# A change to a kernel

A Trainium2 kernel in raw Bass. Each change is traced through the code before it is run; then its result is given, and at the end why.

## The inputs

From the reference program:

~~~python
D_MODEL = 1024
BATCH = 1
SEQ = 2048
DEPTH = 1
CHUNK = 64
ROPE_THETA = 10000.0
EPS = 1e-6
NEG_INF = -1e30
ATT_HEAD_DIM = 64
ATT_WIDTH = D_MODEL // 2
ATT_HEADS = ATT_WIDTH // ATT_HEAD_DIM
ATT_KV_HEADS = ATT_HEADS // 4
ATT_GROUP = ATT_HEADS // ATT_KV_HEADS
KV_WIDTH = ATT_KV_HEADS * ATT_HEAD_DIM
WINDOW = 128
WINDOW_CHUNKS = WINDOW // CHUNK
WIN_KEYS = WINDOW_CHUNKS * CHUNK
HGRN_WIDTH = D_MODEL - ATT_WIDTH
HGRN_EXPAND = 128
HGRN_HEADS = HGRN_WIDTH // HGRN_EXPAND
HGRN_HEAD_K = HGRN_EXPAND
HGRN_HEAD_V = HGRN_WIDTH // HGRN_HEADS
D_MIX = ATT_WIDTH + HGRN_WIDTH
_IN_SIZES = (ATT_WIDTH, KV_WIDTH, KV_WIDTH, ATT_WIDTH,
             HGRN_WIDTH, HGRN_WIDTH, HGRN_WIDTH, HGRN_WIDTH)
P_IN = int(sum(_IN_SIZES))
SPLIT_POINTS = tuple(int(v) for v in np.cumsum(_IN_SIZES)[:-1])
kernel_name = "hybrid_swa_sink_hgrn2_block"
_drawn_inputs = setup_inputs
def setup_inputs(seed: int = 0) -> dict:
    key = jax.random.key(seed)
    ks = jax.random.split(key, 8)
    x = jax.random.normal(ks[0], (BATCH, SEQ, D_MODEL), jnp.float32)
    w_norm_pre = 1.0 + 0.01 * jax.random.normal(ks[1], (DEPTH, D_MODEL), jnp.float32)
    w_in = jax.random.normal(ks[2], (DEPTH, D_MODEL, P_IN), jnp.float32) * D_MODEL ** -0.5
    attn_sinks = 0.5 * jax.random.normal(ks[3], (DEPTH, ATT_HEADS), jnp.float32)
    hgrn_lb = 0.1 * jax.random.normal(ks[4], (DEPTH + 1, HGRN_WIDTH), jnp.float32)
    hgrn_norm = 1.0 + 0.01 * jax.random.normal(ks[5], (DEPTH, HGRN_HEAD_V), jnp.float32)
    w_out = jax.random.normal(ks[6], (DEPTH, D_MIX, D_MODEL), jnp.float32) * D_MIX ** -0.5
    w_norm_post = 1.0 + 0.01 * jax.random.normal(ks[7], (DEPTH, D_MODEL), jnp.float32)
    return {"x": x, "w_norm_pre": w_norm_pre, "w_in": w_in, "attn_sinks": attn_sinks,
            "hgrn_lb": hgrn_lb, "hgrn_norm": hgrn_norm, "w_out": w_out,
            "w_norm_post": w_norm_post}
def setup_inputs(seed=0):
    import zlib
    import numpy as np
    out = dict(_drawn_inputs(seed))
    spreads = {}
    factors = {'w_norm_pre': 3.397, 'attn_sinks': 64.0, 'hgrn_norm': 37.797, 'w_norm_post': 46.243}
    for name, (base, spread) in spreads.items():
        noise = np.random.default_rng([zlib.crc32(name.encode()), seed]).standard_normal(out[name].shape)
        drawn = base * np.exp(spread * noise) if base else spread * noise
        out[name] = __import__('jax').numpy.asarray(drawn.astype(out[name].dtype))
    for name, factor in factors.items():
        out[name] = (out[name] * factor).astype(out[name].dtype)
    return out
~~~

## The kernel

This version passes the check below. Parts that the changes do not touch are left out, as marked.

~~~python
import math
from contextlib import ExitStack
import numpy as np
import concourse.bass as bass
from concourse import mybir
FP32 = mybir.dt.float32
FP32R = mybir.dt.float32r
INT32 = mybir.dt.int32
ALU = mybir.AluOpType
ACT = mybir.ActivationFunctionType
AX = mybir.AxisListType
P = 128
SEQ, D_MODEL = 2048, 1024
N = 512
TILES = SEQ // N
KT = D_MODEL // P
CHUNK = 64
CHUNKS = N // CHUNK
PAIRS = N // P
HEADS = 4
QT = 4
# ... lines 22 to 25 left out
K_TILE, V_TILE = 0, 1
Q0, Z0 = 2, 2 + QT
H0 = Z0 + QT
OUT0 = H0 + 4 * HEADS
WT = OUT0 + KT
ROPE_TILES = [K_TILE] + [Q0 + j for j in range(QT)]
RAW_SLOTS = 4
RAW_SLOT = [w % RAW_SLOTS for w in range(WT)]
SPLIT_SLOT = [s for r in (4, 4, 4, 4, 4, 4, 4, 3, 3) for s in range(r)]
RAW_USES = [RAW_SLOT.count(s) for s in range(RAW_SLOTS)]
assert len(SPLIT_SLOT) == WT and OUT0 == 26
SCORES0 = Z0 + 3
# ... lines 38 to 45 stand in the diff
    return H0 + 4 * h + 1
def value(h):
    return H0 + 4 * h + 2
def gate(h):
    return H0 + 4 * h + 3
# ... lines 51 to 54 left out
FIRST_SPLIT = 2
# ... lines 56 to 58 left out
        self.sem, self.per_tile = sem, per_tile
    def start(self, engine):
        engine.sem_inc(self.sem, self.per_tile)
    def after(self, tile, i):
        assert -self.per_tile <= i < self.per_tile
        return tile * self.per_tile + (self.per_tile + i + 1)
def hybrid_block(nc, x, x_rows, weights, cos, sin, vectors, w_post, squares, out):
    ctx = ExitStack()
    with ctx:
        def sb(name, shape, dt=FP32):
            return ctx.enter_context(nc.sbuf_tensor(name, [P] + shape, dt))
        def sem(name):
            return ctx.enter_context(nc.semaphore(name))
        x_in = sb("x_in", [KT, N])
        h_hi, h_lo = sb("h_hi", [KT, N], FP32R), sb("h_lo", [KT, N], FP32R)
# ... lines 74 to 76 left out
        q_gate = sb("q_gate", [2 * QT, N])
        queries = q_gate[:, 0:QT, :].rearrange("p q n -> p (q n)").rearrange(
            "p (h c j n) -> p h c j n", h=2, c=CHUNKS, j=2)
        k_t = sb("k_t", [2, CHUNK + N])
# ... lines 81 to 87 stand in the diff
        v_r, z_r, h_mix = sb("v_r", [N]), sb("z_r", [N]), sb("h_mix", [N])
        probs = sb("probs", [2, 4, P])
        probs_t = sb("probs_t", [N])
        v_tok = sb("v_tok", [P])
        kv_tok = sb("kv_tok", [2, P])
        a_t = sb("a_t", [P])
# ... lines 94 to 100 stand in the diff
        ident = sq_in[:, 0, :]
        causal = sq_in[:, 1, :].bitcast(INT32)
        first_mask = sb("first_mask", [P])
        w_post_t = sb("w_post_t", [2, N])
        vec = sb("vec", [KT + 1 + 2 * HEADS + 4])
        w_pre, w_head = vec[:, 0:KT], vec[:, KT:KT + 1]
# ... lines 107 to 117 left out
        eps = sb("eps", [1])
        bank = [ctx.enter_context(nc.psum_tensor(f"bank{i}", [P, N], FP32)) for i in range(8)]
        score_b, probs_b, att_b, tok_b, pair_b = bank[3:]
        def acc(w):
            return bank[w % 3]
        y_bank = (score_b, bank[2], bank[0], bank[1]), (probs_b, att_b, tok_b, pair_b)
        x_first = [sem(f"x_first{k}") for k in range(0, KT, 2)]
# ... lines 125 to 128 left out
        stored = [sem(f"stored{i}") for i in range(2)]
        def count(name, per_tile):
            return Count(sem(name), per_tile)
        tile_done = count("tile_done", WT - 2)
        x_summed, y_done = count("x_summed", 1), count("y_done", 8)
# ... lines 134 to 137 left out
        gate_ln, gate_sig = (count(n, QT + HEADS) for n in ("gate_ln", "gate_sig"))
        f_ln, f_sig, f_log, f_exp, f_end = (count(n, HEADS) for n in ("f_ln", "f_sig", "f_log", "f_exp", "f_end"))
# ... lines 140 to 142 left out
        x_squared, h_hi_done = count("x_squared", KT), count("h_hi_done", KT)
        y_squared, x_rstd, y_rstd = count("y_squared", 8), count("x_rstd", 1), count("y_rstd", 4)
        act_step = count("act_step", 2 * (QT + HEADS) + 2 * HEADS + 3 * HEADS * PAIRS + 1 + 4)
        tile_read = count("tile_read", OUT0)
        roped = count("roped", len(ROPE_TILES))
        gate_arg = count("gate_arg", QT + HEADS)
        f_gate, f_scan, f_rel = (count(n, HEADS) for n in ("f_gate", "f_scan", "f_rel"))
# ... lines 150 to 167 stand in the diff
            engine.wait_ge(*loaded(w_loaded[RAW_SLOT[w]], RAW_USES[RAW_SLOT[w]], tile, w // RAW_SLOTS))
        def chunk(c, n=1):
            return slice(c * CHUNK, (c + n) * CHUNK)
# ... lines 171 to 180 left out
            return slice(p * P, (p + 1) * P)
        block = ctx.enter_context(nc.Block())
        @block.sync
# ... lines 184 to 189 stand in the diff
            def load_weights(tile, w):
                sp.wait_ge(lo_split.sem, lo_split.after(tile, before(w, RAW_SLOT)))
                sp.dma_start(w_raw[:, RAW_SLOT[w], :, :],
                             weights[w * P:(w + 1) * P, :].rearrange("p (k m) -> p k m", k=KT)).then_inc(w_loaded[RAW_SLOT[w]], 16)
            def load_residual(t, half):
                k = half * KT // 2
# ... lines 196 to 207 stand in the diff
                    if w == H0:
                        load_x(t + 1, (t + 1) % TILES)
                    if w == WT - 3:
                        load_residual(t, 0)
# ... lines 212 to 227 stand in the diff
                k, part = m // 3, m % 3
                s = SPLIT_SLOT[w]
                stationary, moving = ((w_hi, h_hi), (w_lo, h_hi), (w_hi, h_lo))[part]
                mm = pe.matmul(acc(w)[:, :], stationary[:, s, k, :], moving[:, k, :],
                               start=(m == 0), stop=(m == 3 * KT - 1), skip_group_check=True)
                if last:
                    mm.then_inc(tile_done.sem, 1)
            def out_product(half, k, b, part):
                w = OUT0 + 4 * half + k // 2
                mix, weight = ((mix_hi, w_hi), (mix_lo, w_hi), (mix_hi, w_lo))[part]
                mm = pe.matmul(y_bank[half][b][:, :], mix[:, k, b * P:(b + 1) * P],
# ... lines 239 to 243 left out
            def scores(t, c):
# ... lines 245 to 249 left out
                for b in range(4):
                    g, hp = b // 2, b % 2
                    mm = pe.matmul(score_b[:, pair(b)], queries[:, hp, c, :, :].rearrange("p j n -> p (j n)"),
                                   k_t[:, g, chunk(c, 2)], start=True, stop=True)
                mm.then_inc(scored.sem, 1)
            def turn(t, c):
# ... lines 256 to 258 left out
                for b in range(4):
                    mm = pe.transpose(probs_b[:, pair(b)], probs[:, c % 2, b, :], ident)
                mm.then_inc(turned.sem, 1)
            def weigh(t, c):
                pe.wait_ge(p_turned.sem, p_turned.after(t, c))
                for g in range(2):
                    mm = pe.matmul(att_b[64 * g:64 * g + 64, 0:2 * P], v_tok[:, 64 * g:64 * g + 64],
# ... lines 266 to 294 left out
            def between(t, w, m):
# ... lines 296 to 299 left out
                if m == 4:
                    if 0 <= c < CHUNKS:
                        scores(t, c)
                    if 1 <= c <= CHUNKS:
                        turn(t, c - 1)
                if m == 8:
                    if 1 <= g <= G:
                        pair_turn(t, g - 1)
                    if 0 <= g < G:
# ... lines 309 to 326 stand in the diff
                    if w < 3:
                        pe.wait_ge(y_read.sem, y_read.after(t, (2, 3, 1)[w] - 8))
                    else:
                        pe.wait_ge(tile_read.sem, tile_read.after(t, w - 3))
                    for m in range(3 * KT):
                        if w == 0 and m % 3 == 0:
                            pe.wait_ge(h_lo_done.sem, h_lo_done.after(t, m // 3))
# ... lines 334 to 338 left out
                for i, (k, b) in enumerate(order):
                    for part in range(3):
# ... lines 341 to 343 left out
                        if part == 0 and k == 0 and b:
                            pe.wait_ge(tile_read.sem, tile_read.after(t, OUT0 - 4 + b))
                        if part == 0 and i % 8 == 0 and k == KT - 2:
                            pe.wait_ge(mixh_lo.sem, mixh_lo.after(t, HEADS - 2))
                        mm = out_product(0, k, b, part)
                    if i % 8 == 7:
                        mm.then_inc(tile_done.sem, 1)
                pe.wait_ge(mixh_lo.sem, mixh_lo.after(t, HEADS - 1))
                for b in range(4):
                    for part in range(3):
# ... lines 354 to 361 stand in the diff
                                mm = out_product(1, k, b, part)
                    if w < 3:
                        mm.then_inc(tile_done.sem, 1)
        @block.scalar
        def _(act):
# ... lines 367 to 374 stand in the diff
            def then(tile, instruction):
                instruction.then_inc(act_step.sem, 1)
                act.wait_ge(act_step.sem, act_step.after(tile, links[0]))
                links[0] += 1
            def split_hi(tile, w):
                v = before(w, SPLIT_SLOT)
                if v % WT in (OUT0 + 3, WT - 1):
                    act.wait_ge(y_done.sem, y_done.after(tile, (3 if v % WT == OUT0 + 3 else 7) - (8 if v < 0 else 0)))
                else:
                    place = v % WT - (v % WT > OUT0 + 3)
                    act.wait_ge(tile_done.sem, tile_done.after(tile, place - (tile_done.per_tile if v < 0 else 0)))
                wait_weights(act, tile, w)
                act.activation(w_hi[:, SPLIT_SLOT[w], :, :], w_raw[:, RAW_SLOT[w], :, :], ACT.Copy).then_inc(hi_split.sem, 1)
            def log1p_exp(tile, src, dst):
# ... lines 389 to 401 stand in the diff
            def exp_scores(t, c):
                act.wait_ge(m_sub.sem, m_sub.after(t, c))
                act.activation(sink_d[:, :], sink_d[:, :], ACT.Exp, scale=SCALE)
                act.activation(probs[:, c % 2, :, :], probs[:, c % 2, :, :], ACT.Exp, scale=SCALE).then_inc(p_exp.sem, 1)
            def rstd(tile, src, dst, width, bias=eps[:, :]):
                then(tile, act.activation(dst, src, ACT.Ln, scale=1.0 / width, bias=bias))
                return act.activation(dst, dst, ACT.Exp, scale=-0.5)
            def square_x(tile, k):
                if k == 0:
                    act.wait_ge(x_loaded, tile * 16)
                else:
                    act.wait_ge(x_added.sem, x_added.after(tile, k - 2))
# ... lines 414 to 448 stand in the diff
                        act.wait_ge(o_turned.sem, o_turned.after(t, g - 2))
                        then(t, act.activation(o_tok[:, :], o, ACT.Square, accum_out=o_sq[:, :]))
                        then(t, rstd(t, o_sq[:, :], o_sq[:, :], P))
                        act.activation(o_tok[:, :], o, ACT.Copy, scale=o_sq[:, :]).then_inc(o_normed.sem, 1)
                    for k in H_PARTS.get(s, ()):
                        round_h(t + 1, k)
                    if s - 1 in ROPE_TILES:
                        r = ROPE_TILES.index(s - 1)
                        src, dst = ((f_a, f_b), (f_c, f_d))[r % 2]
                        act.wait_ge(tile_read.sem, tile_read.after(t, s - 1))
                        for b in range(4):
# ... lines 460 to 477 stand in the diff
                        act.activation(probs_t[:, :], probs_b[:, :], ACT.Copy).then_inc(p_turned.sem, 1)
                    if 0 <= g < G:
                        act.wait_ge(to_tok.sem, to_tok.after(t, g))
                        act.activation(kv_tok[:, :, :], tok_b[:, 0:2 * P], ACT.Copy).then_inc(kv_ready.sem, 1)
                    if 0 <= c < 3:
                        exp_scores(t, c)
# ... lines 484 to 490 stand in the diff
                    if 1 <= g <= G and g % PAIRS == 0:
                        head = g // PAIRS - 1
                        act.wait_ge(head_mixed.sem, head_mixed.after(t, head))
                        act.activation(mix_hi[:, QT + head, :], h_mix[:, :], ACT.Copy).then_inc(mixh_hi.sem, 1)
# ... lines 495 to 498 left out
                    if kind == 0:
                        act.wait_ge(f_gate.sem, f_gate.after(t, h))
                        act.activation(f_b[:, :], f_b[:, :], ACT.Ln).then_inc(f_log.sem, 1)
                    if kind == 1:
                        act.wait_ge(f_rel.sem, f_rel.after(t, h))
                        act.activation(decay[:, h % 2, :], g_last[:, :], ACT.Exp)
                        act.activation(f_c[:, :], f_c[:, :], ACT.Exp).then_inc(f_end.sem, 1)
                    for j in MIXA.get(s, ()):
                        act.wait_ge(gated.sem, gated.after(t, CHUNKS - 1))
# ... lines 508 to 516 stand in the diff
                for b in range(4):
                    square_y(t, 1, b)
                    if b == 0:
                        act.wait_ge(y_biased.sem, y_biased.after(t, 0))
                    act.wait_ge(y_squared.sem, y_squared.after(t, 4 + b))
                    rstd(t, y_sq[:, 4 + b:5 + b], y_scale[:, b:b + 1], D_MODEL, y_bias[:, b:b + 1]).then_inc(y_rstd.sem, 1)
                for b, cols in ((0, (0, 1)), (1, (0, 1)), (2, (0, 1)), (3, (0,)), (3, (1,))):
                    pieces = sum(2 - (i in Y_POOL) for i in range(b)) + cols[-1] + 1 - (b in Y_POOL)
                    act.wait_ge(finished.sem, finished.after(t, pieces - 1))
                    if b in Y_POOL:
                        act.wait_ge(finished_pool.sem, finished_pool.after(t, b // 2))
                    act.dma_start(out[bass.ds(t * N + b * P, P), cols[0] * N:(cols[-1] + 1) * N].rearrange("p (h n) -> p h n", n=N),
                                  q_gate[:, 2 * b + cols[0]:2 * b + cols[-1] + 1, :]).then_inc(stored[b // 2], 16)
            assert links[0] == act_step.per_tile, links[0]
# ... lines 531 to 551 stand in the diff
            dve.memset(eps[:, :], EPS)
            dve.memset(carry[:, :, :], 0.0)
            dve.memset(k_t[:, :, :], 0.0)
            dve.memset(v_t[:, 0:CHUNK], 0.0)
# ... lines 556 to 565 stand in the diff
            dve.tensor_tensor(lb_e[:, HEADS:], lb_in[:, HEADS:], lb_m[:, :], ALU.subtract).then_inc(dve_setup, 1)
            dve.wait_ge(act_setup, 1)
            dve.tensor_tensor(lb_m[:, :], lb_e[:, 0:HEADS], lb_e[:, HEADS:], ALU.add).then_inc(lb_step, 1)
# ... lines 569 to 571 left out
            dve.tensor_tensor(lb[:, :], lb_e[:, 0:HEADS], lb_m[:, :], ALU.mult).then_inc(lb_step, 1)
            dve.wait_ge(lb_step, 4)
            dve.tensor_scalar(lb_rest[:, :], lb[:, :], -1.0, 1.0, ALU.mult, ALU.add)
# ... lines 575 to 587 stand in the diff
                w = ROPE_TILES[r]
                src = (f_a, f_c)[r % 2]
                dve.wait_ge(tile_done.sem, tile_done.after(t, w))
                dve.wait_ge(k_dec_done.sem, k_dec_done.after(t, -1))
                dve.wait_ge(roped.sem, roped.after(t, r - 2))
                dve.tensor_copy(src[:, :], acc(w)[:, :]).then_inc(tile_read.sem, 1)
            def rope_turn(t, r):
# ... lines 595 to 600 stand in the diff
                if r == 0:
                    for g in range(2):
                        rows = slice(64 * g, 64 * g + 64)
                        last = dve.tensor_tensor(k_t[rows, g, CHUNK:], a[rows, :], b[rows, :], ALU.add)
                else:
                    dve.wait_ge(stored[0], t * 32 + 32)
# ... lines 607 to 618 stand in the diff
                dve.wait_ge(a_u.sem, a_u.after(t, g))
                dve.scalar_tensor_tensor(after, state, pair_decay[:, h % 2, p:p + 1], pair_b[:, P:2 * P],
                                         ALU.mult, ALU.add).then_inc(state_done.sem, 1)
# ... lines 622 to 641 left out
            def mix_pair(t, g):
# ... lines 643 to 646 left out
                dve.tensor_scalar(h_mix[:, pair(p)], pair_b[:, 3 * P:4 * P], w_head, None, ALU.mult).then_inc(mixed.sem, 1)
                if p == PAIRS - 1:
                    dve.wait_ge(mixed.sem, mixed.after(t, g))
                    dve.tensor_tensor(h_mix[:, :], h_mix[:, :], z_r[:, :], ALU.mult).then_inc(head_mixed.sem, 1)
            def copy_y(t, half, b):
                dve.wait_ge(y_squared.sem, y_squared.after(t, 4 * half + b))
                dve.tensor_tensor(q_gate[:, 2 * b + half, :], y_bank[half][b][:, :], w_post_t[:, half, :], ALU.mult).then_inc(y_read.sem, 1)
            with dve.Fori(0, TILES) as t:
# ... lines 655 to 679 stand in the diff
                        dve.wait_ge(mixh_hi.sem, mixh_hi.after(t, HEADS - 1))
                        dve.tensor_tensor(mix_lo[:, KT - 1, :], h_mix[:, :], mix_hi[:, KT - 1, :], ALU.subtract).then_inc(mixh_lo.sem, 1)
                    for k in H_PARTS.get(s, ()):
                        low_h(t + 1, k)
                    if s - 2 in ROPE_TILES:
                        rope_turn(t, ROPE_TILES.index(s - 2))
# ... lines 686 to 710 stand in the diff
                        dve.wait_ge(f_sig.sem, f_sig.after(t, h_of))
                        then(t, dve.tensor_scalar(f_b[:, :], f_a[:, :], lb_rest[:, h_of:h_of + 1], lb[:, h_of:h_of + 1],
# ... lines 713 to 719 stand in the diff
                        softmax_sums(t, c)
                    if 1 <= c <= CHUNKS:
# ... lines 722 to 728 stand in the diff
                            dve.tensor_copy(k_t[:, :, 0:CHUNK], k_t[:, :, N:])
                            dve.tensor_copy(v_t[:, 0:CHUNK], v_t[:, N:])
                    if kind == 0:
                        dve.wait_ge(f_log.sem, f_log.after(t, h_of))
                        dve.tensor_tensor_scan(f_c[:, :], reset[:, :], f_b[:, :], 0.0, ALU.mult, ALU.add).then_inc(f_scan.sem, 1)
# ... lines 734 to 737 left out
                for b in range(4):
# ... lines 739 to 742 left out
                    dve.wait_ge(y_read.sem, y_read.after(t, 4 + b))
                    for half in range(b in Y_POOL, 2):
                        y = q_gate[:, 2 * b + half, :]
                        dve.scalar_tensor_tensor(y, y, y_scale[:, b:b + 1], x_in[:, 2 * b + half, :], ALU.mult, ALU.add).then_inc(finished.sem, 1)
            assert links[0] == dve_step.per_tile, links[0]
        @block.gpsimd
        def _(pool):
# ... lines 750 to 756 stand in the diff
                pool.tensor_tensor(w_lo[:, s, :, :], w_raw[:, RAW_SLOT[w], :, :], w_hi[:, s, :, :], ALU.subtract).then_inc(lo_split.sem, 1)
            def norm_probs(t, c):
                pr = probs[:, c % 2, :, :]
                pool.wait_ge(p_inv.sem, p_inv.after(t, c))
                pool.tensor_tensor(pr, pr, s_inv[:, :].unsqueeze(2).broadcast_to([P, 4, P]), ALU.mult).then_inc(p_normed.sem, 1)
            def add_x(tile, k):
# ... lines 763 to 773 stand in the diff
                    h_of, kind = divmod(s - 1 - H0, 4) if H0 < s <= OUT0 else (0, None)
                    if kind == 2:
                        pool.wait_ge(f_exp.sem, f_exp.after(t, h_of))
                        pool.wait_ge(a_u.sem, a_u.after(t, PAIRS * h_of - 1))
                        pool.tensor_tensor(k_dec[:, :], f_a[:, :], f_b[:, :], ALU.mult).then_inc(k_dec_done.sem, 1)
# ... lines 779 to 809 left out
def weight_tiles(w_in, w_out):
    head = lambda start, j: slice(start + 64 * j, start + 64 * j + 64)
    starts = np.cumsum([0, 512, 128, 128, 512, 512, 512, 512])
    q_a, k_a, v_a, z_a, q_r, f_r, i_r, z_r = (int(v) for v in starts)
# ... lines 814 to 830 left out
def kernel(x, w_norm_pre, w_in, attn_sinks, hgrn_lb, hgrn_norm, w_out, w_norm_post):
# ... lines 832 to 838 left out
    vectors = np.concatenate([by_partition(w_norm_pre), by_partition(hgrn_norm),
# ... lines 840 to 854 left out
~~~

## The check

Each version is built for the chip and then run in the instruction-level simulator with its race detector on. The run must end, and the outputs must be finite and agree with the reference within bounds. A version can fail by a data race, a semaphore race, a deadlock, NaN or inf, wrong values, a read of memory that it has not written, or a refusal by the build. The simulator fills memory that was never written with NaN and refuses most reads of bytes that still belong to an earlier tile.

## Change 1, to the kernel above

~~~diff
--- before.py
+++ after.py
@@ -38,8 +38,8 @@
 PAIR0 = H0 + 3
 XSQ = [s for s in range(PAIR0 + 3, OUT0) if (s - 1 - H0) % 4 != 0][:KT]
 MIXA = {SCORES0 + CHUNKS + 3: (0, 1), SCORES0 + CHUNKS + 4: (2, 3)}
-XSUM = OUT0
-H_PARTS = {XSUM + 1: (0, 1, 2), XSUM + 2: (3, 4, 5), XSUM + 3: (6, 7)}
+H_PARTS = {OUT0 + 1: (0, 1, 2), OUT0 + 2: (3, 4, 5), OUT0 + 3: (6, 7)}
+XSUM = 2
 def forget(h):
     return H0 + 4 * h
 def query(h):
@@ -81,7 +81,7 @@
         v_t = sb("v_t", [CHUNK + N])
         cos_t, sin_t = sb("cos_t", [N]), sb("sin_t", [N])
         f_a, f_b, f_c, f_d = (sb(f"f_{c}", [N]) for c in "abcd")
-        g_a = sb("g_a", [N])
+        g_a, g_b = sb("g_a", [N]), sb("g_b", [N])
         q_dec = sb("q_dec", [PAIRS, 3, CHUNK])
         k_end = sb("k_end", [PAIRS, 3, CHUNK])
         k_dec = sb("k_dec", [N])
@@ -94,7 +94,7 @@
         o_tok = sb("o_tok", [P])
         carry = sb("carry", [HEADS, P])
         ring = sb("ring", [2, P])
-        x_sq, x_acc = sb("x_sq", [N]), sb("x_acc", [N])
+        x_sq, x_acc, x_scale = sb("x_sq", [N]), sb("x_acc", [N]), sb("x_scale", [N])
         reset = sb("reset", [N])
         ones = sb("ones", [P])
         sq_in = sb("sq_in", [2, P])
@@ -150,18 +150,20 @@
         a_masked, state_done, mixed = (count(n, G) for n in ("a_masked", "state_done", "mixed"))
         head_mixed = count("head_mixed", HEADS)
         m_sub, p_inv, gated = (count(n, CHUNKS) for n in ("m_sub", "p_inv", "gated"))
-        h_scaled, h_lo_done = count("h_scaled", KT), count("h_lo_done", KT)
+        h_lo_done = count("h_lo_done", KT)
+        gate_done = count("gate_done", QT + HEADS)
+        f_arg, f_d_scaled = count("f_arg", HEADS), count("f_d_scaled", HEADS)
         y_read, y_biased, finished = count("y_read", 8), count("y_biased", 1), count("finished", 8 - len(Y_POOL))
-        dve_step = count("dve_step", len(ROPE_TILES) + CHUNKS * 4 + 1 + HEADS * 2)
+        dve_step = count("dve_step", 1 + len(ROPE_TILES) + CHUNKS * 4 + 1 + HEADS * 2)
         dve_setup, lb_step = sem("dve_setup"), sem("lb_step")
-        act_setup = sem("act_setup")
+        act_setup, odd_added, vec_loaded = sem("act_setup"), sem("odd_added"), sem("vec_loaded")
         lo_split = count("lo_split", WT)
         k_dec_done, k_chunk_end, k_end_done = (count(n, HEADS) for n in ("k_dec_done", "k_chunk_end", "k_end_done"))
         p_normed = count("p_normed", CHUNKS)
         mixa_lo, mixh_lo = count("mixa_lo", QT), count("mixh_lo", HEADS)
         x_added = count("x_added", KT - 1)
         y_scaled, finished_pool = count("y_scaled", 2), count("finished_pool", 2)
-        sq_added = sem("sq_added")
+        even_added = sem("even_added")
         def loaded(sems, uses, tile, i, n=1):
             return (sems, tile * (16 * n * uses) + 16 * n * (i + 1))
         def wait_weights(engine, tile, w):
@@ -184,6 +186,7 @@
         def _(sp):
             def load_x(tile, row):
                 sp.wait_ge(h_lo_done.sem, h_lo_done.after(tile, -1))
+                sp.wait_ge(x_squared.sem, x_squared.after(tile, -1))
                 sp.wait_ge(finished.sem, finished.after(tile - 1, -1))
                 sp.wait_ge(finished_pool.sem, finished_pool.after(tile - 1, -1))
                 sp.dma_start(x_in[:, :, :], x[bass.ts(row, P), :].rearrange("p (k n) -> p k n", k=KT)).then_inc(x_loaded, 16)
@@ -196,12 +199,15 @@
                 sp.wait_ge(h_lo_done.sem, h_lo_done.after(t + 1, k + KT // 2 - 1))
                 sp.dma_start(x_in[:, k:k + KT // 2, :].rearrange("p (b h) n -> p b (h n)", h=2),
                              x_rows[bass.ds(t * N + half * 2 * P, 2 * P), :].rearrange("(b p) f -> p b f", p=P)).then_inc(res_loaded, 16)
+            for w in range(FIRST_SPLIT):
+                load_weights(0, w)
             for k in range(0, KT, 2):
                 sp.dma_start(x_in[:, k:k + 2, :], x[0:P, k * N:(k + 2) * N].rearrange("p (k n) -> p k n", n=N)).then_inc(x_first[k // 2], 16)
             with sp.Fori(0, TILES) as t:
-                for w in range(WT):
-                    load_weights(t, w)
-                    if w == 0:
+                for v in range(WT):
+                    w = (v + FIRST_SPLIT) % WT
+                    load_weights(t + (v + FIRST_SPLIT) // WT, w)
+                    if v == 0:
                         sp.wait_ge(roped.sem, roped.after(t, -1))
                         sp.dma_start(cos_t[:, :], cos[bass.ts(t, P), :]).then_inc(tables_loaded, 16)
                         sp.dma_start(sin_t[:, :], sin[bass.ts(t, P), :]).then_inc(tables_loaded, 16)
@@ -212,16 +218,15 @@
                     if w == WT - 1:
                         load_residual(t, 1)
             for w in range(FIRST_SPLIT):
-                load_weights(TILES, w)
-            for w in range(FIRST_SPLIT):
                 wait_weights(sp, TILES, w)
             sp.wait_ge(stored[0], 32 * (TILES + 1))
-            sp.wait_ge(stored[1], 48 * (TILES + 1))
+            sp.wait_ge(stored[1], 48 * TILES + 32)
         @block.tensor
         def _(pe):
             for c in (tile_done, x_summed, y_done, scored, turned, weighed, to_tok, a_u, o_done, o_turned):
                 c.start(pe)
             def sum_x(tile):
+                pe.wait_ge(y_read.sem, y_read.after(tile, -4))
                 pe.wait_ge(x_added.sem, x_added.after(tile, KT - 2))
                 pe.matmul(probs_b[:, :], ones[:, :], x_acc[:, :], start=True, stop=True).then_inc(x_summed.sem, 1)
             def products(w, m, last):
@@ -309,18 +314,14 @@
                         pair_to_tok(t, g)
                 if m == 12 and 1 <= c <= CHUNKS:
                     weigh(t, c - 1)
-                if m == 12 and w == XSUM:
-                    sum_x(t + 1)
+                if m == 0 and w == XSUM:
+                    sum_x(t)
                 if m == 16 and 0 <= g < G:
                     pair_products(t, g)
             pe.wait_ge(dve_setup, 1)
-            for k in range(0, KT, 2):
-                pe.wait_ge(sq_added, k // 2 + 1)
-                mm = pe.matmul(probs_b[:, :], ones[:, :], q_gate[:, k, :], start=(k == 0), stop=(k == KT - 2))
-            mm.then_inc(x_summed.sem, 1)
-            for i in range(5):
+            for i in range(3):
                 pe.matmul(tok_b[:, :], ones[:, :], reset[:, :], start=True, stop=True)
-            pe.wait_ge(stored[1], 48)
+            pe.wait_ge(stored[1], 32)
             with pe.Fori(0, TILES) as t:
                 for w in range(OUT0):
                     pe.wait_ge(lo_split.sem, lo_split.after(t, w))
@@ -354,8 +355,6 @@
                         mm = out_product(0, KT - 1, b, part)
                 for w in range(4):
                     pe.wait_ge(lo_split.sem, lo_split.after(t, OUT0 + 4 + w))
-                    if w == 0:
-                        pe.wait_ge(x_rstd.sem, x_rstd.after(t + 1, 0))
                     for b in range(4):
                         for k in (2 * w, 2 * w + 1):
                             for part in range(3):
@@ -367,8 +366,8 @@
             for c in (hi_split, gate_ln, gate_sig, f_ln, f_sig, f_log, f_exp, f_end, p_exp, p_turned, kv_ready,
                       o_normed, mixa_hi, mixh_hi, x_squared, h_hi_done, y_squared, x_rstd, y_rstd, act_step):
                 c.start(act)
+            act.dma_start(vec[:, :], vectors).then_inc(vec_loaded, 16)
             act.preload_act_table_set("natural_log_exp_and_others")
-            act.dma_start(vec[:, :], vectors).then_inc(stored[1], 16)
             for i in range(2):
                 act.dma_start(sq_in[:, i, :], squares[:, i * P:(i + 1) * P]).then_inc(stored[1], 16)
             links = [0]
@@ -389,13 +388,10 @@
                 then(tile, act.activation(dst, src, ACT.Abs))
                 then(tile, act.activation(dst, dst, ACT.Exp, scale=-1.0))
                 return act.activation(dst, dst, ACT.Ln, bias=1.0)
-            def gate_first(t, w, i):
-                act.wait_ge(tile_done.sem, tile_done.after(t, w))
-                if i == QT:
-                    act.wait_ge(tile_read.sem, tile_read.after(t, Z0 + QT - 1))
-                elif i:
-                    act.wait_ge(tile_read.sem, tile_read.after(t, Z0 + i - 1 if i < QT else gate(i - QT - 1)))
-                log1p_exp(t, acc(w)[:, :], g_a[:, :]).then_inc(gate_ln.sem, 1)
+            def gate_first(t, i):
+                act.wait_ge(tile_read.sem, tile_read.after(t, Z0 + i if i < QT else gate(i - QT)))
+                act.wait_ge(gate_done.sem, gate_done.after(t, i - 1))
+                log1p_exp(t, g_b[:, :], g_a[:, :]).then_inc(gate_ln.sem, 1)
             def gate_second(t, i):
                 act.wait_ge(gate_arg.sem, gate_arg.after(t, i))
                 act.activation(g_a[:, :], g_a[:, :], ACT.Exp).then_inc(gate_sig.sem, 1)
@@ -414,35 +410,36 @@
                 dst = x_acc if k == 0 else x_sq
                 act.activation(dst[:, :], x_in[:, k, :], ACT.Square).then_inc(x_squared.sem, 1)
             def round_h(tile, k):
-                act.wait_ge(h_scaled.sem, h_scaled.after(tile, k))
-                act.activation(h_hi[:, k, :], x_in[:, k, :], ACT.Copy).then_inc(h_hi_done.sem, 1)
+                act.activation(h_hi[:, k, :], x_in[:, k, :], ACT.Copy, scale=w_pre[:, k:k + 1]).then_inc(h_hi_done.sem, 1)
             def square_y(t, half, b):
                 i = 4 * half + b
                 act.wait_ge(y_done.sem, y_done.after(t, i))
                 act.wait_ge(y_squared.sem, y_squared.after(t, i - 1))
                 act.activation(f_c[:, :], y_bank[half][b][:, :], ACT.Square, accum_out=y_sq[:, i:i + 1]).then_inc(y_squared.sem, 1)
-            for k in range(KT):
-                if k % 2 == 0:
-                    act.wait_ge(x_first[k // 2], 16)
-                act.activation(q_gate[:, k, :], x_in[:, k, :], ACT.Square).then_inc(x_squared.sem, 1)
             for h in range(2):
                 act.dma_start(w_post_t[:, h, :], w_post[:, h * N:(h + 1) * N]).then_inc(stored[0], 16)
             act.wait_ge(dve_setup, 2)
             act.activation(lb_e[:, :], lb_e[:, :], ACT.Exp).then_inc(act_setup, 1)
-            split_hi(0, 0)
-            act.wait_ge(x_summed.sem, x_summed.after(0, 0))
-            act.activation(x_acc[:, :], probs_b[:, :], ACT.Ln, scale=1.0 / D_MODEL, bias=eps[:, :]).then_inc(act_setup, 1)
-            act.wait_ge(act_setup, 2)
-            act.activation(x_acc[:, :], x_acc[:, :], ACT.Exp, scale=-0.5).then_inc(x_rstd.sem, 1)
-            for k in range(KT):
+            for w in range(FIRST_SPLIT):
+                split_hi(0, w)
+            act.wait_ge(vec_loaded, 16)
+            def first_square(k):
+                act.activation(q_gate[:, k, :], x_in[:, k, :], ACT.Square).then_inc(x_squared.sem, 1)
+            for k in range(0, KT, 2):
+                act.wait_ge(x_first[k // 2], 16)
                 round_h(0, k)
-                if k == 5:
-                    split_hi(0, 1)
+                round_h(0, k + 1)
+                first_square(k)
+            for k in range(1, KT, 2):
+                first_square(k)
             with act.Fori(0, TILES) as t:
                 for s in range(WT):
                     g, c = s - PAIR0, s - SCORES0
                     h, kind = divmod(s - 1 - H0, 4) if H0 < s <= OUT0 else (0, None)
                     z = s - 1 - Z0 if 0 <= s - 1 - Z0 < QT else None
+                    if s == XSUM:
+                        act.wait_ge(x_summed.sem, x_summed.after(t, 0))
+                        rstd(t, probs_b[:, :], x_scale[:, :], D_MODEL).then_inc(x_rstd.sem, 1)
                     if 1 <= g <= G:
                         o = tok_b[:, 2 * P:3 * P]
                         act.wait_ge(o_done.sem, o_done.after(t, g - 1))
@@ -460,18 +457,16 @@
                             act.dma_start(dst[32 * b:32 * b + 32, :],
                                           src[32 * (b ^ 1):32 * (b ^ 1) + 32, :]).then_inc(swapped[r % 2], 16)
                     if z is not None:
-                        gate_first(t, s - 1, z)
+                        gate_first(t, z)
                     if kind == 0:
-                        act.wait_ge(tile_done.sem, tile_done.after(t, forget(h)))
-                        act.wait_ge(k_dec_done.sem, k_dec_done.after(t, h - 1))
-                        act.wait_ge(roped.sem, roped.after(t, QT))
-                        log1p_exp(t, acc(forget(h))[:, :], f_a[:, :]).then_inc(f_ln.sem, 1)
+                        act.wait_ge(tile_read.sem, tile_read.after(t, forget(h)))
+                        log1p_exp(t, f_b[:, :], f_a[:, :]).then_inc(f_ln.sem, 1)
                     if kind == 1:
                         act.wait_ge(f_scan.sem, f_scan.after(t, h))
                         act.activation(f_d[:, :], f_c[:, :], ACT.Exp)
                         act.activation(f_b[:, :], f_c[:, :], ACT.Exp, scale=-1.0).then_inc(f_exp.sem, 1)
                     if kind == 3:
-                        gate_first(t, gate(h), QT + h)
+                        gate_first(t, QT + h)
                     if 1 <= c <= CHUNKS:
                         act.wait_ge(turned.sem, turned.after(t, c - 1))
                         act.activation(v_tok[:, :], att_b[:, 2 * P:3 * P], ACT.Copy)
@@ -484,7 +479,7 @@
                     if z is not None:
                         gate_second(t, z)
                     if kind == 0:
-                        act.wait_ge(tile_read.sem, tile_read.after(t, forget(h)))
+                        act.wait_ge(f_arg.sem, f_arg.after(t, h))
                         act.activation(f_a[:, :], f_a[:, :], ACT.Exp).then_inc(f_sig.sem, 1)
                     if kind == 3:
                         gate_second(t, QT + h)
@@ -508,9 +503,6 @@
                         act.activation(mix_hi[:, j, :], q_gate[:, QT + j, :], ACT.Copy).then_inc(mixa_hi.sem, 1)
                     if s in XSQ:
                         square_x(t + 1, XSQ.index(s))
-                    if s == XSUM:
-                        act.wait_ge(x_summed.sem, x_summed.after(t + 1, 0))
-                        rstd(t, probs_b[:, :], x_acc[:, :], D_MODEL).then_inc(x_rstd.sem, 1)
                     if s == OUT0 + 4:
                         for b in range(4):
                             square_y(t, 0, b)
@@ -531,21 +523,17 @@
         @block.vector
         def _(dve):
             for c in (tile_read, roped, gate_arg, f_gate, f_scan, f_rel, a_masked, state_done, mixed,
-                      head_mixed, m_sub, p_inv, gated, h_scaled, h_lo_done, y_read, y_biased, finished, dve_step):
+                      head_mixed, m_sub, p_inv, gated, gate_done, f_arg, f_d_scaled, h_lo_done, y_read, y_biased, finished, dve_step):
                 c.start(dve)
             links = [0]
             def then(tile, instruction):
                 instruction.then_inc(dve_step.sem, 1)
                 dve.wait_ge(dve_step.sem, dve_step.after(tile, links[0]))
                 links[0] += 1
-            def scale_h(tile, k):
-                if k == 0:
-                    dve.wait_ge(x_rstd.sem, x_rstd.after(tile, 0))
-                dve.scalar_tensor_tensor(x_in[:, k, :], x_in[:, k, :], w_pre[:, k:k + 1], x_acc[:, :],
-                                         ALU.mult, ALU.mult).then_inc(h_scaled.sem, 1)
             def low_h(tile, k):
                 dve.wait_ge(h_hi_done.sem, h_hi_done.after(tile, k))
-                dve.tensor_tensor(h_lo[:, k, :], x_in[:, k, :], h_hi[:, k, :], ALU.subtract).then_inc(h_lo_done.sem, 1)
+                dve.scalar_tensor_tensor(h_lo[:, k, :], x_in[:, k, :], w_pre[:, k:k + 1], h_hi[:, k, :],
+                                         ALU.mult, ALU.subtract).then_inc(h_lo_done.sem, 1)
             dve.memset(ones[:, :], 1.0)
             dve.memset(reset[:, :].rearrange("p (c n) -> p c n", n=CHUNK)[:, :, 1:CHUNK], 1.0)
             dve.memset(reset[:, :].rearrange("p (c n) -> p c n", n=CHUNK)[:, :, 0:1], 0.0).then_inc(dve_setup, 1)
@@ -556,10 +544,7 @@
             dve.memset(a_t[:, :], 0.0)
             dve.memset(first_mask[:, 0:CHUNK], NEG_INF)
             dve.memset(first_mask[:, CHUNK:P], 0.0)
-            for k in range(0, KT, 2):
-                dve.wait_ge(x_squared.sem, x_squared.after(0, k + 1))
-                dve.tensor_tensor(q_gate[:, k, :], q_gate[:, k, :], q_gate[:, k + 1, :], ALU.add).then_inc(sq_added, 1)
-            dve.wait_ge(stored[1], 48)
+            dve.wait_ge(vec_loaded, 16)
             dve.tensor_tensor(lb_m[:, :], lb_in[:, 0:HEADS], lb_in[:, HEADS:], ALU.max).then_inc(lb_step, 1)
             dve.wait_ge(lb_step, 1)
             dve.tensor_tensor(lb_e[:, 0:HEADS], lb_in[:, 0:HEADS], lb_m[:, :], ALU.subtract)
@@ -575,13 +560,20 @@
             dve.tensor_scalar(sink8[:, :], sink_in, 1.0 / SCALE, None, ALU.mult)
             dve.wait_ge(hi_split.sem, hi_split.after(0, 0))
             dve.tensor_tensor(w_lo[:, 0, :, :], w_raw[:, 0, :, :], w_hi[:, 0, :, :], ALU.subtract).then_inc(lo_split.sem, 1)
-            for k in range(0, KT, 2):
-                scale_h(0, k)
-                scale_h(0, k + 1)
-                if k:
-                    dve.wait_ge(h_lo_done.sem, h_lo_done.after(0, k - 1))
+            for k in range(KT):
                 low_h(0, k)
-            low_h(0, KT - 1)
+            for i in range(QT):
+                if i < QT - 1:
+                    dve.wait_ge(x_squared.sem, x_squared.after(0, QT + 1 + i))
+                    if i:
+                        dve.wait_ge(odd_added, i)
+                    dve.tensor_tensor(x_acc[:, :], x_acc[:, :] if i else q_gate[:, 1, :], q_gate[:, 3 + 2 * i, :],
+                                      ALU.add).then_inc(odd_added, 1)
+                else:
+                    dve.wait_ge(even_added, QT - 1)
+                    dve.wait_ge(odd_added, QT - 1)
+                    dve.tensor_tensor(x_acc[:, :], x_acc[:, :], x_sq[:, :], ALU.add).then_inc(x_added.sem, x_added.per_tile)
+            dve.wait_ge(stored[1], 32)
             def per_chunk(ap):
                 return ap.rearrange("p (c n) -> p c n", n=CHUNK)
             def rope_copy(t, r):
@@ -595,6 +587,8 @@
                 a, b = ((f_a, f_b), (f_c, f_d))[r % 2]
                 if r == 0:
                     dve.wait_ge(tables_loaded, t * 32 + 32)
+                    dve.tensor_tensor(cos_t[:, :], cos_t[:, :], x_scale[:, :], ALU.mult)
+                    then(t, dve.tensor_tensor(sin_t[:, :], sin_t[:, :], x_scale[:, :], ALU.mult))
                 dve.wait_ge(*loaded(swapped[r % 2], (3, 2)[r % 2], t, r // 2, 4))
                 dve.tensor_tensor(a[:, :], a[:, :], cos_t[:, :], ALU.mult)
                 then(t, dve.tensor_tensor(b[:, :], b[:, :], sin_t[:, :], ALU.mult))
@@ -607,12 +601,16 @@
                     last = dve.tensor_tensor(queries[:, (r - 1) // 2, :, (r - 1) % 2, :], per_chunk(a[:, :]),
                                              per_chunk(b[:, :]), ALU.add)
                 last.then_inc(roped.sem, 1)
-            def gate_first(t, w, i):
+            def gate_scale(t, w, i):
+                dve.wait_ge(tile_done.sem, tile_done.after(t, w))
+                dve.wait_ge(gate_done.sem, gate_done.after(t, i - 1))
+                dve.tensor_tensor(g_b[:, :], acc(w)[:, :], x_scale[:, :], ALU.mult).then_inc(tile_read.sem, 1)
+            def gate_first(t, i):
                 dve.wait_ge(gate_ln.sem, gate_ln.after(t, i))
-                dve.scalar_tensor_tensor(g_a[:, :], acc(w)[:, :], 0.0, g_a[:, :], ALU.min, ALU.subtract).then_inc(gate_arg.sem, 1)
-            def gate_second(t, w, i, dst):
+                dve.scalar_tensor_tensor(g_a[:, :], g_b[:, :], 0.0, g_a[:, :], ALU.min, ALU.subtract).then_inc(gate_arg.sem, 1)
+            def gate_second(t, i, dst):
                 dve.wait_ge(gate_sig.sem, gate_sig.after(t, i))
-                dve.tensor_tensor(dst, acc(w)[:, :], g_a[:, :], ALU.mult).then_inc(tile_read.sem, 1)
+                dve.tensor_tensor(dst, g_b[:, :], g_a[:, :], ALU.mult).then_inc(gate_done.sem, 1)
             def carry_state(t, g):
                 h, p = divmod(g, PAIRS)
                 state, after = states(g)
@@ -655,25 +653,34 @@
                 for s in range(WT):
                     g, c = s - PAIR0, s - SCORES0
                     h_of, kind = divmod(s - 1 - H0, 4) if H0 < s <= OUT0 else (0, None)
+                    if 0 <= s - 1 - Z0 < QT:
+                        gate_scale(t, s - 1, s - 1 - Z0)
+                    if kind == 3:
+                        gate_scale(t, gate(h_of), QT + h_of)
+                    if kind == 0:
+                        dve.wait_ge(tile_done.sem, tile_done.after(t, forget(h_of)))
+                        dve.wait_ge(k_dec_done.sem, k_dec_done.after(t, h_of - 1))
+                        dve.wait_ge(roped.sem, roped.after(t, QT))
+                        dve.tensor_tensor(f_b[:, :], acc(forget(h_of))[:, :], x_scale[:, :], ALU.mult).then_inc(tile_read.sem, 1)
                     if s - 1 in ROPE_TILES:
                         rope_copy(t, ROPE_TILES.index(s - 1))
                     if s - 1 == V_TILE:
                         dve.wait_ge(tile_done.sem, tile_done.after(t, V_TILE))
-                        dve.tensor_copy(v_t[:, CHUNK:], acc(V_TILE)[:, :]).then_inc(tile_read.sem, 1)
+                        dve.wait_ge(x_rstd.sem, x_rstd.after(t, 0))
+                        dve.tensor_tensor(v_t[:, CHUNK:], acc(V_TILE)[:, :], x_scale[:, :], ALU.mult).then_inc(tile_read.sem, 1)
                     if kind == 2:
                         dve.wait_ge(tile_done.sem, tile_done.after(t, query(h_of)))
                         dve.wait_ge(o_done.sem, o_done.after(t, PAIRS * h_of - 1))
+                        dve.wait_ge(f_d_scaled.sem, f_d_scaled.after(t, h_of))
                         dve.tensor_tensor(q_dec[:, :, 0::2, :], by_pair(acc(query(h_of))[:, :]), by_pair(f_d[:, :]),
                                           ALU.mult).then_inc(tile_read.sem, 1)
                         dve.wait_ge(tile_done.sem, tile_done.after(t, value(h_of)))
-                        dve.tensor_copy(v_r[:, :], acc(value(h_of))[:, :]).then_inc(tile_read.sem, 1)
+                        dve.tensor_tensor(v_r[:, :], acc(value(h_of))[:, :], x_scale[:, :], ALU.mult).then_inc(tile_read.sem, 1)
                         dve.wait_ge(f_end.sem, f_end.after(t, h_of))
                         d = decay[:, h_of % 2, :].rearrange("p (q c) -> p q c", c=2)
                         dve.tensor_tensor(pair_decay[:, h_of % 2, :], d[:, :, 0], d[:, :, 1], ALU.mult)
                         dve.wait_ge(tile_read.sem, tile_read.after(t, query(h_of)))
                         dve.tensor_tensor(q_dec[:, :, 1, :], q_dec[:, :, 2, :], decays(h_of, 0), ALU.mult)
-                    for k in H_PARTS.get(s, ()):
-                        scale_h(t + 1, k)
                     if 1 <= g <= G and c >= CHUNKS:
                         mix_pair(t, g - 1)
                     if g == G:
@@ -686,25 +693,25 @@
                     if 0 <= c < CHUNKS:
                         softmax_first(t, c)
                     if 0 <= s - 1 - Z0 < QT:
-                        gate_first(t, s - 1, s - 1 - Z0)
+                        gate_first(t, s - 1 - Z0)
                     if kind == 0:
                         dve.wait_ge(f_ln.sem, f_ln.after(t, h_of))
-                        dve.scalar_tensor_tensor(f_a[:, :], acc(forget(h_of))[:, :], 0.0, f_a[:, :], ALU.min,
-                                                 ALU.subtract).then_inc(tile_read.sem, 1)
+                        dve.scalar_tensor_tensor(f_a[:, :], f_b[:, :], 0.0, f_a[:, :], ALU.min, ALU.subtract).then_inc(f_arg.sem, 1)
                     if kind == 1:
                         dve.wait_ge(f_exp.sem, f_exp.after(t, h_of))
                         then(t, dve.tensor_copy(g_last[:, :], per_chunk(f_c[:, :])[:, :, CHUNK - 1]))
                         dve.tensor_tensor(per_chunk(f_c[:, :]), g_last[:, :].unsqueeze(2).broadcast_to([P, CHUNKS, CHUNK]),
                                           per_chunk(f_c[:, :]), ALU.subtract).then_inc(f_rel.sem, 1)
+                        dve.tensor_tensor(f_d[:, :], f_d[:, :], x_scale[:, :], ALU.mult).then_inc(f_d_scaled.sem, 1)
                     if kind == 3:
-                        gate_first(t, gate(h_of), QT + h_of)
+                        gate_first(t, QT + h_of)
                     if 1 <= g <= G and c < CHUNKS:
                         mix_pair(t, g - 1)
                     if 0 <= c < 3:
                         softmax_sums(t, c)
                     if 0 <= s - 1 - Z0 < QT:
-                        dve.wait_ge(stored[1], t * 48 + 48)
-                        gate_second(t, s - 1, s - 1 - Z0, q_gate[:, s - 1 - Z0 + QT, :])
+                        dve.wait_ge(stored[1], t * 48 + 32)
+                        gate_second(t, s - 1 - Z0, q_gate[:, s - 1 - Z0 + QT, :])
                     if 0 <= g < G and kind == 0:
                         carry_state(t, g)
                     if kind == 0:
@@ -713,7 +720,7 @@
                                                   ALU.mult, ALU.add))
                         dve.tensor_scalar(f_a[:, :], f_b[:, :], -1.0, 1.0, ALU.mult, ALU.add).then_inc(f_gate.sem, 1)
                     if kind == 3:
-                        gate_second(t, gate(h_of), QT + h_of, z_r[:, :])
+                        gate_second(t, QT + h_of, z_r[:, :])
                     if 0 <= g < G and kind != 0:
                         carry_state(t, g)
                     if 3 <= c < CHUNKS:
@@ -722,7 +729,7 @@
                         gates = q_gate[:, QT:, chunk(c - 1)]
                         dve.wait_ge(weighed.sem, weighed.after(t, c - 1))
                         if c == 1:
-                            dve.wait_ge(tile_read.sem, tile_read.after(t, Z0 + QT - 1))
+                            dve.wait_ge(gate_done.sem, gate_done.after(t, QT - 1))
                         dve.tensor_tensor(gates, att_b[:, 0:2 * P].rearrange("p (j n) -> p j n", j=QT), gates,
                                           ALU.mult).then_inc(gated.sem, 1)
                         if c == CHUNKS:
@@ -750,7 +757,6 @@
             for c in (lo_split, k_dec_done, k_chunk_end, k_end_done, p_normed, mixa_lo, mixh_lo, x_added,
                       y_scaled, finished_pool):
                 c.start(pool)
-            x_added.start(pool)
             def split_lo(tile, w):
                 pool.wait_ge(hi_split.sem, hi_split.after(tile, w))
                 s = SPLIT_SLOT[w]
@@ -763,11 +769,12 @@
                 pool.wait_ge(x_squared.sem, x_squared.after(tile, k))
                 pool.wait_ge(x_added.sem, x_added.after(tile, k - 2))
                 pool.tensor_tensor(x_acc[:, :], x_acc[:, :], x_sq[:, :], ALU.add).then_inc(x_added.sem, 1)
-            for k in (1, 3, 5):
-                pool.wait_ge(h_hi_done.sem, h_hi_done.after(0, k))
-                pool.wait_ge(h_lo_done.sem, h_lo_done.after(0, k - 1))
-                pool.tensor_tensor(h_lo[:, k, :], x_in[:, k, :], h_hi[:, k, :], ALU.subtract).then_inc(h_lo_done.sem, 1)
             split_lo(0, 1)
+            for i in range(1, QT):
+                pool.wait_ge(x_squared.sem, x_squared.after(0, i))
+                if i > 1:
+                    pool.wait_ge(even_added, i - 1)
+                pool.tensor_tensor(x_sq[:, :], x_sq[:, :] if i > 1 else q_gate[:, 0, :], q_gate[:, 2 * i, :], ALU.add).then_inc(even_added, 1)
             with pool.Fori(0, TILES) as t:
                 for s in range(WT):
                     g, c = s - PAIR0, s - SCORES0
~~~

### Trace

1. Hunks in order.
 - XSUM becomes 2. `H_PARTS` keeps slots OUT0+1..OUT0+3.
 - Buffers `g_b` and `x_scale` are added.
 - Counts: `h_scaled` goes; `gate_done`, `f_arg`, `f_d_scaled` come; `dve_step` gains 1; `odd_added`, `vec_loaded` and `even_added` are new.
 - SP: `load_x` waits `x_squared`; weight loads are rotated by FIRST_SPLIT; the final `stored[1]` target changes.
 - PE: `sum_x` waits `y_read` and moves to w=2, m=0 in `probs_b`; the setup sum and the `x_rstd` wait go.
 - ACT: `vec` gets its own semaphore; gates read `g_b`; `round_h` scales by `w_pre`; setup is reordered; the rstd is taken at s=2.
 - DVE: `scale_h` goes; `low_h` fuses the scale; x_scale multiplies tables, v, gates, forget and `f_d`; setup sums odd squares.
 - Pool: the second `x_added.start` and the k=1,3,5 `h_lo` block go; even squares are summed after `split_lo(0, 1)`.

2. Setup squares. ACT issues 0,2,4,6,1,3,5,7. Pool i=1 waits `x_squared.after(0,1)` = 10, so squares 0 and 2 exist; i=2 and 3 get 4 and 6. DVE waits 14, 15, 16 for square 3, then 5, then 7. `even_added` and `odd_added` each reach 3 before the joining add. Every q_gate row is written before its read.

3. Can `x_added` be met early? Pool's start gives 7 and DVE's last add gives 7. `sum_x(0)` waits `after(0,6)` = 14, and `square_x(1,1)` and `add_x(1,1)` wait `after(1,-1)` = 14. Both parts are needed, and Pool adds more only after 14. This closes.

4. x_scale lifetime. `sum_x(t)` waits `y_read.after(t,-4)` = 8t+5, which is half 1, b 0 of tile t-1, the reader of `probs_b`. ACT waits `x_summed.after(t,0)` = t+2 and writes x_scale. DVE's readers in tile t-1 precede that `y_read` in its queue, so the overwrite is ordered. The first reader, V at s=2, waits `x_rstd.after(t,0)`; `rope_turn(t,0)` stands later in the same slot. `dve_step` gains exactly the one new `then`, the sin_t multiply.

5. With the `h_scaled` wait gone, can `round_h(t+1,k)` overwrite h_hi under PE? At s=OUT0=26 ACT's gate i=7 waits `tile_read` of tile 25, and DVE waited `tile_done` 25 before that read. `round_h` starts at s=27, so all reads of h_hi are done. `low_h` follows `h_hi_done`, and DVE has itself waited for tile 25. Closed.

6. Gates. `gate_scale` for i waits `gate_done` i-1 before writing g_b. ACT waits `tile_read` before reading g_b and `gate_done` i-1 before overwriting g_a. Tile reads stay in order 0..25: forget at kind 0, query and value at kind 2, gate at kind 3. `f_b` waits `k_dec_done` of h-1 and `roped` QT. `f_d` is scaled after `f_exp` and waited before the query multiply. `gated` at c=1 waits `gate_done` 3. No fault appears in the printed lines.

7. `stored[1]` now has two setup DMAs: 32, then 48 per tile. The waits 32, `t * 48 + 32` and `48 * TILES + 32` agree. `vec` readers on ACT and DVE wait `vec_loaded` 16, and ACT's lb_e work follows `dve_setup` 2.

8. SP rotation. Loads of w=0 and 1 precede the loop; v=0 gives w=2, v=32 gives (t+1, 0) and v=33 gives (t+1, 1). Each slot still receives its uses in order. For tile 0, w=4 waits `lo_split.after(0, 0)` = 34+0+1 = 35 before refilling raw slot 0. At s=2, ACT waits for PE at w=2, whose hi split must come earlier. The placement of the loop's splits is left out, but FIRST_SPLIT=2 in the passing version leaves nothing printed that makes a cycle.

9. Who meets `lo_split` 35? Pool's start gives 34. DVE's setup line `w_lo[:, 0, ...] ... .then_inc(lo_split.sem, 1)` gives one, and Pool's `split_lo(0, 1)` gives another. Before the change Pool first ran k=1, whose `h_lo_done.after(0, 0)` needed DVE's `low_h(0, 0)`, queued behind DVE's split of w=0. Pool's increment was thus ordered second.
 The removed block took that wait with it. `split_lo(0, 1)` now waits only `hi_split.after(0, 1)` = 36. ACT now issues both setup splits back to back, while DVE needs `hi_split.after(0, 0)` = 35 and finishes in its own time. Nothing from DVE's split reaches Pool before its increment.

10. Does another wait close it? For Pool's side, `dve_setup` 2 through ACT covers only DVE work before the lb_e subtract, ahead of the w_lo split. So 34+1 can come from either increment. PE at w=0 waits `lo_split` 35. Its products also wait `h_lo_done.after(0, 0)`, which DVE raises after its split. The Trainium skill states that VectorE's queue is strict FIFO, so PE's data is probably protected, but the semaphore wait itself stays ambiguous.
 SP has no such second guard. At 35 it issues `load_weights(0, 4)` into `w_raw[:, 0]`, while DVE may still be reading that slot if Pool supplied the count. The `roped.after(0, -1)` wait is met by the start increment and does not help.

11. Weighing. The arithmetic rescaling, the lifetimes of x_scale and g_b, and the other counts hold. The fault is the lost order between two engines' increments of `lo_split`, met at value 35 by PE at w=0 and by SP at w=4. It is a semaphore race in the code on every schedule; the overwrite of raw slot 0 is its possible data consequence. The forecast is that the detector reports the semaphore race first.

Verdict before the run: it fails with a semaphore race (chance of passing: 10 in 100).

### Result

The version failed with a semaphore race.

~~~text
SemaphoreRace: SP (I-91) waits for semaphore $171 lo_split >= 35, which can be met by DVE (I-2865) (incremented it to 35) and also by Pool (I-3699) (incremented it to 36): on hardware the wait may pass after either.
~~~

## Trying a fix

Step 9 found it: the message's 35 is DVE's setup split of `w_lo[:, 0]`, its 36 Pool's `split_lo(0, 1)`, and SP's wait is for `w_raw` slot 0. The repair can order Pool's increment after DVE's; a Pool wait on `lo_split` does that directly.

~~~diff
--- before.py
+++ after.py
@@ -770,4 +770,5 @@
                 pool.wait_ge(x_added.sem, x_added.after(tile, k - 2))
                 pool.tensor_tensor(x_acc[:, :], x_acc[:, :], x_sq[:, :], ALU.add).then_inc(x_added.sem, 1)
+            pool.wait_ge(lo_split.sem, lo_split.after(0, 0))
             split_lo(0, 1)
             for i in range(1, QT):
~~~

Pool's start gives 34, so only DVE's split can meet the new wait at 35. Pool's 36 then follows it, and the waits of SP and PE at 35 become unambiguous. DVE reaches that split without needing Pool's setup sums, so no cycle appears. No count changes. The remaining risk is a second fault in this large change, perhaps a left-out reader of `f_d` or `f_b`, but the printed counts and lifetimes close. Chance of passing: 80 in 100.

The patched version passed the check.

The patched version passed in the simulator, though it was not run on a chip. The patch cures the fault: DVE's split must finish before Pool can raise `lo_split` again. It gives up the overlap of Pool's split of w=1 with DVE's split of w=0, and it holds Pool's even sums behind DVE's split as well. That order is not the only one that the rule allows: Pool's increment could instead be ordered after the waits of SP and PE for 35. The pass covers the hunks together, not each one alone.

## Why change 1 failed

The deciding rule is that an increment which a wait does not count, but which can also meet it, must be ordered after the wait or after the increments it counts. Before the change, Pool's k=1 wait on `h_lo_done.after(0, 0)` gave that order, because DVE raised it after its own split.

A chip could be harmed (not run): if Pool counts first, SP may load w=4 into `w_raw[:, 0]` while DVE still reads it. The Trainium skill says that the engines run in parallel and synchronise only through semaphores.

The trace in hindsight. The trace's forecast was right, and steps 9 and 10 decided it. Step 10's remark that PE's products at w=0 have a second guard in `h_lo_done` holds in the code.

Step 8 rested partly on left-out lines for where ACT's loop splits stand. The patched version differs from the failing one only by the added wait, so its pass settles, in the simulator, the doubts on the weight rotation and on left-out readers of `f_d` and `f_b`.

To carry over. When a change deletes or moves work on one engine, check whether a wait in it was what ordered that engine's next increment behind another engine's increment of the same counting semaphore, or behind the wait that does not count it.
